# A change to a kernel

A Trainium2 kernel in Tile. Each change is traced through the code before it is run; then its result is given, and at the end why.

## The inputs

From the reference program:

~~~python
D_MODEL = 1024
BATCH = 1
SEQ = 1024
DEPTH = 1
GRID_W = 64
CTX_LEN = 256
SSD_HEADS = 16
SSD_HEAD_DIM = 64
SSD_INNER = SSD_HEADS * SSD_HEAD_DIM
SSD_GROUPS = 2
SSD_STATE = 128
SSD_CONV = 5
SSD_CHUNK = 128
SSD_XBC = SSD_INNER + 2 * SSD_GROUPS * SSD_STATE
SSD_COLS = SSD_XBC + 2 * SSD_HEADS
FFT_GROUPS = 4
FFT_GROUP_DIM = 128
FFT_WIDTH = FFT_GROUPS * FFT_GROUP_DIM
GMLP_GROUPS = 4
GMLP_GROUP_DIM = 128
GMLP_WIDTH = GMLP_GROUPS * GMLP_GROUP_DIM
GMLP_CHUNK = 128
N_BRANCH = 3
D_FF = 2816
FFN_CONV = 3
EPS = 1e-6
OFF_DT = SSD_XBC
OFF_Z = SSD_COLS
OFF_FFT = OFF_Z + SSD_INNER
OFF_GMLP = OFF_FFT + FFT_WIDTH
OFF_GATE = OFF_GMLP + 2 * GMLP_WIDTH
IN_COLS = OFF_GATE + N_BRANCH * D_MODEL
IN_SPLIT = (OFF_DT, OFF_Z, OFF_FFT, OFF_GMLP, OFF_GATE)
kernel_name = "hybrid_ssd_fnet_gmlp_convffn_dit"
_first_inputs = setup_inputs
_narrow_inputs = setup_inputs
~~~

The reference program's inputs, by name, type and shape:

~~~text
x: float32 [1, 1024, 1024]
c: float32 [1, 1024]
ctx: float32 [1, 256, 1024]
c_ctx: float32 [1024]
w_mod: float32 [1, 1024, 6144]
b_mod: float32 [1, 6144]
norm1_w: float32 [1, 1024]
w_in: float32 [1, 1024, 7200]
ssd_conv_w: float32 [1, 5, 1536]
ssd_conv_b: float32 [1, 1536]
ssd_a_log: float32 [1, 2, 16]
ssd_dt_bias: float32 [1, 2, 16]
ssd_d: float32 [1, 16]
ssd_norm_w: float32 [1, 1024]
gmlp_w_s: float32 [1, 4, 128, 128]
gmlp_b_s: float32 [1, 4, 128]
w_ssd_o: float32 [1, 1024, 1024]
w_fft_o: float32 [1, 512, 1024]
w_gmlp_o: float32 [1, 512, 1024]
w_out: float32 [1, 1024, 1024]
norm2_w: float32 [1, 1024]
ffn_w_up: float32 [1, 1024, 5632]
ffn_conv_w: float32 [1, 3, 5632]
ffn_conv_b: float32 [1, 5632]
ffn_w_down: float32 [1, 2816, 1024]
final_norm_w: float32 [1024]
~~~

## The kernel

This version passes the check below. Parts that the changes do not touch are left out, as marked.

~~~python
import math
from contextlib import ExitStack, nullcontext
import concourse.bass as bass
import concourse.tile as tile
from concourse import mybir
from concourse._compat import with_exitstack
F32 = mybir.dt.float32
F32R = mybir.dt.float32r
AF = mybir.ActivationFunctionType
ALU = mybir.AluOpType
AX = mybir.AxisListType
P = 128
D = 1024
KT = D // P
L = 1024
LC = 256
NH = 16
NCH = L // P
D_FF = 2816
NFF = D_FF // P
EPS = 1e-6
NE, NO = 258, 256
GELU_C = 2.0 * math.sqrt(2.0 / math.pi)
# ... lines 24 to 29 stand in the diff
    V, S, G, PE, SY = nc.vector, nc.scalar, nc.gpsimd, nc.tensor, nc.sync
    def pool(name, bufs=1, **kw):
        return tc.alloc_tile_pool(name=name, bufs=bufs, **kw)
    const = pool("const")
    wpool = pool("wpool", bufs=6)
    mpool = pool("mpool", bufs=2)
    hpool = pool("hpool", bufs=16)
    tpool = pool("tpool", bufs=2, side="right")
    pss = pool("pss", bufs=1, space=bass.MemoryType.PSUM)
    psm = pool("psm", bufs=2, space=bass.MemoryType.PSUM)
    dram = pool("dram", space=bass.MemoryType.DRAM)
    def ps_big(name):
        return psm.tile([P, 1024], F32, tag="mm", name=name)
    def ps_small(name, tag="c"):
        return pss.tile([P, 512], F32, tag=tag, name=name)
    def load(shape, src, name, p=None):
        t = (p or const).tile(shape, F32, name=name, tag=name)
        SY.dma_start(t, src)
        return t
    def bc(ap, shape):
        return ap.broadcast_to(shape)
    cvec = load([P, KT, 2], a["cvec"], "cvec")
    mkp = pool("mkp", side="right")
    sp = pool("sp", side="right")
    s2 = pool("s2", bufs=2, side="right")
    ddp = pool("ddp", side="right")
    ctxp = pool("ctxp", side="right")
    cst = load([P, 2, P], a["consts"][:, 0:2, :], "cst")
    ident, ones = cst[:, 0, :], cst[:, 1, :]
    xT = [mpool.tile([P, 4, L], F32, tag="m", name=f"xT{i}") for i in range(2)]
    for k in range(KT):
        SY.dma_start(xT[k // 4][:, k % 4, :], a["xT"][k])
    wm0 = []
    def load_mod(k):
        r = []
        for i in range(2):
            wm = hpool.tile([P, 4, 256], F32, tag="h", name=f"wm{k}{i}")
            SY.dma_start(wm, a["wmod0"][k, :, 4 * i:4 * i + 4, :])
            r.append(wm)
        wm0.append(r)
    bmod = load([P, 48], a["bmod"], "bmod")
    n1w = load([P, KT], a["n1w"], "n1w")
    load_mod(0)
    ctxT = [tpool.tile([P, 4, LC], F32, tag="acc", name=f"ctxT{i}") for i in range(2)]
    for i in range(2):
        SY.dma_start(ctxT[i], a["ctxT"][4 * i:4 * i + 4].rearrange("k p t -> p k t"))
    wraw = {}
    def wload(t):
        wraw[t] = wpool.tile([P, D], F32, tag="w", name=f"wx{t}r")
        SY.dma_start(wraw[t].rearrange("p (k c) -> p k c", k=KT), a["win"][T_XBC + t])
    wload(8)
    load_mod(1)
    wdr = ctxp.tile([P, KT, 32], F32, tag="tmp", name="wdr", bufs=2)
    SY.dma_start(wdr, a["wdt"])
    load_mod(2)
    wload(10)
    for k in range(3, KT):
        load_mod(k)
    cw = load([P, 12, 5], a["convw"], "convw")
    cb_ = load([P, 12], a["convb"], "convb")
    dtb = const.tile([P, 32], F32, name="dtb")
    SY.dma_start(dtb, a["dtbias"].partition_broadcast(P))
    aneg = const.tile([P, 32], F32, name="aneg")
    SY.dma_start(aneg, a["alog"].partition_broadcast(P))
    msk = load([P, 2, P], a["consts"][:, 2:4, :], "msk", mkp)
    mge, mle = msk[:, 0, :], msk[:, 1, :]
    expo = const.tile([P, 16], F32, name="expo")
    V.memset(expo, -0.5)
    sc_ = const.tile([P, KT, 2], F32, name="silc")
    S.activation(sc_, cvec, AF.Tanh, scale=0.5)
    V.scalar_tensor_tensor(sc_, sc_, 1.0, cvec, op0=ALU.add, op1=ALU.mult)
    V.tensor_scalar(sc_, sc_, 0.5, None, op0=ALU.mult)
    csp = const.tile([P, KT, 4], F32R, name="csp")
    S.activation(csp[:, :, 0:2], sc_, AF.Copy)
    V.tensor_tensor(csp[:, :, 2:4], sc_, csp.bitcast(F32)[:, :, 0:2], op=ALU.subtract)
    sel = const.tile([4, 2], F32, name="sel")
    V.tensor_tensor(sel, ident[0:4, 0:2], ident[0:4, 2:4], op=ALU.add)
    def late_consts():
        r = [load(sh, a[n], n) for sh, n in (([P, KT], "n2w"), ([P, KT], "nfw"), ([P, KT], "ssdd"), ([P, KT], "ssdn"),
                                             ([P, 44, 3], "fconvw"), ([P, 44], "fconvb"))]
        return r
    def wsplit(src, shape, name, lo_eng=None, raw=None):
# ... lines 112 to 119 left out
        S.activation(h, r, AF.Copy)
        (lo_eng or G).tensor_tensor(l, r, h.bitcast(F32), op=ALU.subtract)
# ... lines 122 to 126 left out
    def mm3(outs, w, xs, nk, start=True, stop=True, k0=0):
        wh, wl = w
        for k in range(nk):
            xh, xl = xs(k0 + k)
            st, sp = start and k == 0, stop and k == nk - 1
            for o, sl in outs:
                PE.matmul(o, wh[:, k, :], xh[:, sl], start=st, stop=False)
            for o, sl in outs:
                PE.matmul(o, wh[:, k, :], xl[:, sl], start=False, stop=False)
            for o, sl in outs:
                last_op["mm"] = PE.matmul(o, wl[:, k, :], xh[:, sl], start=False, stop=sp)
    def f32(t):
        return t.bitcast(F32)
    def halves(ps):
        return [(ps[:, 0:512], slice(0, 512)), (ps[:, 512:1024], slice(512, 1024))]
    def split(src, hi, lo, lo_eng=None):
        S.activation(hi, src, AF.Copy)
        return (lo_eng or G).tensor_tensor(lo, src, hi.bitcast(F32), op=ALU.subtract)
    last_op = {}
    def rstd_bcast(ss, n, dim, out, diag, tags, name, scale=1.0):
# ... lines 147 to 149 left out
        G.tensor_tensor(r_[:, 0:n], v_[:, 0:n], expo[:, 0:n], op=ALU.pow)
        for i, tg in enumerate(tags):
# ... lines 152 to 158 left out
            if out is not None:
                S.activation(out[:, 512 * i:512 * i + w_], ps[:, 0:w_], AF.Copy)
# ... lines 161 to 165 left out
    qx = [tpool.tile([P, L], F32, tag=("tmp", "zz")[i], name=f"qx{i}", bufs=1) for i in range(2)]
# ... lines 167 to 174 left out
    V.tensor_tensor(qx[0], qx[0], qx[1], op=ALU.add)
    tok_sums(psx, qx[0], NCH)
    ssx = psx[:, 0:NCH]
    rbx = tpool.tile([P, L], F32, tag="tmp", name="rbx", bufs=1)
    dgx = tpool.tile([P, L], F32, tag="zz", name="dgx", bufs=1)
# ... lines 180 to 189 left out
        V.tensor_tensor(qc[0][j], qc[0][j], qc[1][j], op=ALU.add)
    V.tensor_tensor(qc[0][0], qc[0][0], qc[0][1], op=ALU.add)
# ... lines 192 to 195 left out
    rbc = ctxp.tile([P, LC], F32, tag="acc", name="rbc", bufs=2)
# ... lines 197 to 203 left out
    def mod_rows(k):
        for i in range(2):
# ... lines 206 to 208 left out
            S.activation(wh, wm, AF.Copy)
            (G if i == 0 and k > 1 else V).tensor_tensor(wl, wm, f32(wh), op=ALU.subtract)
# ... lines 211 to 216 left out
    Hr = [dram.tile([P, L], F32, name=f"Hr{k}") for k in range(KT)]
# ... lines 218 to 220 left out
    for k in range(KT):
# ... lines 222 to 234 left out
        V.scalar_tensor_tensor(xk, xk, Al, rbx, op0=ALU.mult, op1=ALU.mult)
        last_op["hh"] = S.activation(hh[k], xk, AF.Identity, bias=shl)
        V.scalar_tensor_tensor(hl[k], xk, shl, f32(hh[k]), op0=ALU.add, op1=ALU.subtract)
        raws.append((k, xk, shl))
        ck = ctxT[k // 4][:, k % 4, :]
        V.scalar_tensor_tensor(ck, ck, Ac, rbc, op0=ALU.mult, op1=ALU.mult)
        S.activation(hch[:, k, :], ck, AF.Identity, bias=shc)
        last_op["h"] = V.scalar_tensor_tensor(hcl[:, k, :], ck, shc, f32(hch)[:, k, :],
                                              op0=ALU.add, op1=ALU.subtract)
    for k, xk, shl in raws:
        S.activation(xk, xk, AF.Identity, bias=shl)
# ... lines 246 to 248 left out
        V.tensor_scalar(cw, cw, 0.5, None, op0=ALU.mult)
        V.tensor_scalar(cb_, cb_, 0.5, None, op0=ALU.mult)
# ... lines 251 to 254 left out
    def conv5(ps, n, t, acc):
        S.activation(acc, ps, AF.Identity, bias=cb_[:, t:t + 1], scale=cw[:, t, 2:3])
        for j in (1, 3, 0, 4):
            o = j - 2
            lo, hi = max(0, -o), min(n, n - o)
            V.scalar_tensor_tensor(acc[:, lo:hi], ps[:, lo + o:hi + o], cw[:, t, j:j + 1], acc[:, lo:hi],
                                   op0=ALU.mult, op1=ALU.add)
    def silu_half(dst, acc, tmp):
        S.activation(tmp, acc, AF.Tanh)
        V.scalar_tensor_tensor(dst, tmp, 1.0, acc, op0=ALU.add, op1=ALU.mult)
    def dt_chain(src, n, pl, nm, keep):
# ... lines 266 to 276 left out
        S.activation(w, w, AF.Exp, scale=-1.0)
        V.tensor_scalar(r, w, 2.0, None, op0=ALU.add)
        V.reciprocal(r, r)
        V.tensor_tensor(w, w, r, op=ALU.mult)
        V.tensor_tensor(t2, w, w, op=ALU.mult)
# ... lines 282 to 284 left out
        V.scalar_tensor_tensor(q, q, 1.0, w, op0=ALU.add, op1=ALU.mult)
        V.tensor_scalar(u, u, 0.0, None, op0=ALU.max)
        dt = keep.tile(sh, F32, name="dt" + nm, tag="dt" + nm)
        V.scalar_tensor_tensor(dt, q, 2.0, u, op0=ALU.mult, op1=ALU.add)
        la = tl("la")
        V.tensor_tensor(la, dt, bc(aneg.unsqueeze(1), sh), op=ALU.mult)
# ... lines 291 to 303 left out
        V.tensor_tensor(wd, pt3, r, op=ALU.subtract)
        S.activation(wd, wd, AF.Exp)
        V.tensor_tensor(wd, wd, dt, op=ALU.mult)
        S.activation(et, pt3, AF.Exp)
        return dt, cum, wd, et, r
    Std = dram.tile([2, 2, P, 512], F32, name="Std")
    wdt = ctxp.tile([P, KT, 64], F32R, name="wdt")
    S.activation(wdt[:, :, 0:32], wdr, AF.Copy)
    G.tensor_tensor(wdt[:, :, 32:64], wdr, f32(wdt)[:, :, 0:32], op=ALU.subtract)
    def dt_mm(outs, xs):
        for k in range(KT):
            for q in range(2):
                for o, sl in outs:
                    PE.matmul(o, wdt[:, k, :], xs(k)[q][:, sl], start=k + q == 0, stop=k + q == KT)
    def ctx_dt():
        ps = ps_small("psdc", "y")
        dt_mm([(ps[0:64, 0:LC], slice(0, LC))], hc)
        s_ = ctxp.tile([64, LC], F32, tag="acc", name="dtc_s", bufs=2)
        S.activation(s_, ps[0:64, 0:LC], AF.Copy)
        _, _, wd, et, _ = dt_chain(s_, 2, ctxp, "c", ctxp)
        return wd, et
    def latent_dt():
        ps = [ps_small(f"psdl{q}", ("c", "c2")[q]) for q in range(2)]
        dt_mm([(ps[q][0:64, :], slice(512 * q, 512 * q + 512)) for q in range(2)], hx)
        s_ = tpool.tile([64, L], F32, tag="tmp", name="dt_s", bufs=1)
        for q in range(2):
            S.activation(s_[:, 512 * q:512 * q + 512], ps[q][0:64, :], AF.Copy)
        return dt_chain(s_, NCH, ddp, "l", sp)
    cm = []
    def ctx_post(t, ps):
        Xc, Bc = cm[0:2]
        acc_ = ctxp.tile([P, LC], F32, tag="acc", name=f"cacc{t}", bufs=2)
# ... lines 336 to 343 left out
        S.activation(dst, pv, AF.Copy)
    def ctx_tile(t, wt=None):
        wt = wt or win(T_XBC + t, f"wc{t}")
        ps = ps_small(f"psc{t}", ("y", "c")[t % 2])
        mm3([(ps[:, 0:LC], slice(0, LC))], wt, hc, KT)
        ctx_post(t, ps)
    def ctx_state(g):
        Xc, Bc, xws, st = cm
        for d_ in range(2):
# ... lines 353 to 355 left out
            for c in order:
# ... lines 357 to 361 left out
                pss_.append(p_)
# ... lines 363 to 366 left out
    Xd = [dram.tile([NCH, P, 512], F32, name=f"Xd{g}") for g in range(2)]
    Ud = [dram.tile([P, L], F32, name=f"Ud{g}") for g in range(4)]
    Fd = [dram.tile([P, L], F32, name=f"Fd{g}") for g in range(4)]
    yacc, scr = {}, {}
    def xbc_mm(t, ctx_too=False):
# ... lines 372 to 382 left out
        mm3([(pc[:, 0:LC], slice(0, LC))], wt, hc, KT)
        return ps, pc
    def xbc_post(t, ps, dst):
        ac = tpool.tile([P, L], F32, tag="acc", name=f"acc{t}")
        conv5(ps, L, t, ac)
        tm = tpool.tile([P, L], F32, tag="tmp", name=f"tmp{t}", bufs=1)
        silu_half(ac if dst is None else dst, ac, tm)
        return ac
    def tok_major(src, nm, dst, tags=("t", "t")):
        for i in range(2):
# ... lines 393 to 396 left out
            S.activation(dst[:, 4 * i:4 * i + 4, :], p_.rearrange("p (c x) -> p c x", c=4), AF.Copy)
    def f_tile(g):
# ... lines 399 to 401 left out
        f_ = tpool.tile([P, L], F32, tag="tmp", name=f"fs{g}", bufs=1)
        S.activation(f_, ps, AF.Copy)
# ... lines 404 to 407 left out
    def x_tile(g, i, ctx_too=False):
# ... lines 409 to 414 left out
        S.activation(y[:, i, :], ac, AF.Copy, scale=ssdd[:, t:t + 1])
        xt_ = tpool.tile([P, NCH, P], F32, tag="tmp", name=f"xt{t}", bufs=1)
# ... lines 417 to 459 left out
    def state_step(st, X, c, d_, g, Bt):
        o = d_ * 16 + g * 8
        xw = scr[d_, g][:, 512:1024].rearrange("p (h q) -> p h q", h=8)
        G.tensor_tensor(xw, X.rearrange("p (h q) -> p h q", h=8),
# ... lines 464 to 467 left out
        G.tensor_tensor(ns.rearrange("p (h q) -> p h q", h=8), st.rearrange("p (h q) -> p h q", h=8),
# ... lines 469 to 475 left out
    def ssd_group(g, BT, Bt, CT):
        st0 = []
        for d_ in range(2):
            st0.append(s2.tile([P, 512], F32, tag=f"st{d_}", name=f"st{d_}{g}i"))
            SY.dma_start(st0[d_], Std[d_, g])
        stf, stb = st0
        scr[0, g] = tpool.tile([P, L], F32, tag="zz", name=f"scr0{g}", bufs=1)
# ... lines 483 to 488 left out
        S.activation(cbr, pcb.rearrange("p (c q) -> p c q", c=NCH), AF.Copy)
        for c in range(NCH):
# ... lines 491 to 493 left out
            y_off(g, c, 0, stf, CT, G)
# ... lines 495 to 497 left out
            for hg in range(2):
                E = rload(c, 0, g, hg, "rf", "rf")
                rs = rload(c, 1, g, hg, "rs", "rs")
                Gm = s3.tile([P, 4, P], F32, tag="G", name=f"G{g}{c}{hg}")
                for h in range(4):
# ... lines 503 to 506 left out
                    S.activation(Gm[:, h, :], cbm[:, 0, :], AF.Copy, scale=dtl[:, c, f:f + 1])
                S.activation(E, E, AF.Exp)
                for h in range(4):
                    f = g * 8 + hg * 4 + 16 + h
                    S.activation(rs[:, h, :], cbm[:, 1, :], AF.Copy, scale=dtl[:, c, f:f + 1])
# ... lines 512 to 540 left out
    Rd = dram.tile([NCH, 32, P], F32, name="Rd")
# ... lines 542 to 546 left out
    S.activation(Rs_, psr[:, 0:2 * P].rearrange("p (i q) -> p i q", i=2), AF.Copy)
# ... lines 548 to 562 left out
        V.tensor_scalar(ssdn, ssdn, 0.5, None, op0=ALU.mult)
# ... lines 564 to 566 left out
    Sg = [[dram.tile([P, L], F32, name=f"Sg{b}{d}") for d in range(8)] for b in range(3)]
    Gm = [dram.tile([P, L], F32, name=f"Gm{g}") for g in range(4)]
    Uf = [dram.tile([P, NE + NO], F32, name=f"Uf{i}") for i in range(5)]
    psq = [ps_small("psq0", "t"), None]
    def gelu(ps, dst, nm):
        x2 = tpool.tile([P, L], F32, tag="acc", name="x2" + nm)
        S.activation(x2, ps, AF.Square)
        G.tensor_scalar(x2, x2, 0.044715, 1.0, op0=ALU.mult, op1=ALU.add)
        V.tensor_tensor(x2, x2, ps, op=ALU.mult)
        S.activation(x2, x2, AF.Tanh, scale=0.5 * GELU_C)
        V.scalar_tensor_tensor(dst, x2, 1.0, ps, op0=ALU.add, op1=ALU.mult)
    def u_tile(g):
# ... lines 579 to 581 left out
        u_ = tpool.tile([P, L], F32, tag="tmp", name=f"us{g}", bufs=1)
        gelu(ps, u_, f"u{g}")
        SY.dma_start(Ud[g], u_)
    def z_tile(g, i, qz):
# ... lines 586 to 589 left out
        th = tpool.tile([P, L], F32, tag="acc", name=f"th{t}")
        last_op["z"] = S.activation(th, ps, AF.Tanh, scale=0.5)
        V.scalar_tensor_tensor(th, th, 1.0, ps, op0=ALU.add, op1=ALU.mult)
        yv = yacc[g][:, i, :]
        V.tensor_tensor(yv, yv, th, op=ALU.mult)
# ... lines 595 to 597 left out
        q = tpool.tile([P, L], F32, tag="tmp", name=f"yq{t}", bufs=1)
        S.activation(q, yv, AF.Square)
        (G if i % 2 else V).tensor_tensor(qz, qz, q, op=ALU.add)
        if i == 3:
            tok_sums(psq[g], qz, NCH)
    def y_norm(g, tags):
        rb = tpool.tile([P, L], F32, tag="zz", name=f"rby{g}", bufs=1)
        dg = tpool.tile([P, L], F32, tag="tmp", name=f"dgy{g}", bufs=1)
# ... lines 606 to 619 left out
    gp = pool("gp", bufs=2, side="right")
# ... lines 621 to 624 left out
    for g in range(4):
        f_ = fp.tile([P, L], F32, name=f"fT{g}", tag="fT", bufs=2)
        SY.dma_start(f_, Fd[g])
        fT.append(f_)
    tabs = []
    for cs in range(2):
        tb = fp.tile([P, 4, NEO], F32, name=f"tab{cs}", tag="tab", bufs=2)
        SY.dma_start(tb, a["tabl"][cs].rearrange("l p k -> p l k"))
        tabs.append(tb)
    tp = fp.tile([P, 4, 2, 4, 64], F32, name="tp")
    tm_ = fp.tile([P, 4, 2, 4, 64], F32, name="tm")
    for g in range(4):
        psF = [ps_small(f"psF{g}{i}", ("c", "c2")[i]) for i in range(2)]
        for l_ in range(NCH):
            PE.matmul(psF[l_ // 4][:, (l_ % 4) * P:(l_ % 4 + 1) * P], fT[g][:, l_ * P:(l_ + 1) * P], tabc,
                      start=True, stop=True)
        c1 = fp.tile([P, 512], F32, name=f"c1{g}", tag="c1", bufs=2)
        S.activation(c1, psF[0], AF.Copy)
# ... lines 643 to 645 left out
        last_op["F"] = V.tensor_tensor(tm_[:, :, :, g, :], cv, pv, op=ALU.subtract)
    tpf = tp.rearrange("p l s g c -> p l (s g c)")
    tmf = tm_.rearrange("p l s g c -> p l (s g c)")
    for u in (0, 1, 4, 2, 3):
# ... lines 650 to 652 left out
        for par, (tt, c0, n) in enumerate(((tpf, 0, NE), (tmf, NE, NO))):
# ... lines 654 to 657 left out
            S.activation(uh[0:M, c0:c0 + n], ps[0:M, 0:n], AF.Copy)
        SY.dma_start(Uf[u][0:M], uh[0:M])
    fp.release()
    def v_front(g, tag="zz"):
        wsT = gp.tile([P, P], F32, name=f"wsT{g}", tag="wsT")
        SY.dma_start(wsT, a["wsT"][g])
        bsb = gp.tile([P, P], F32, name=f"bsb{g}", tag="bsb")
# ... lines 665 to 668 left out
        with tc.high_priority(offset=CRIT):
            if tag == "acc":
                v_ = tpool.tile([P, L], F32, tag=tag, name=f"vT{g}")
            else:
                v_ = tpool.tile([P, L], F32, tag=tag, name=f"vT{g}", bufs=1)
            gelu(ps, v_, f"v{g}")
        return g, v_, wsT, bsb
    def v_back(g, v_, wsT, bsb):
        vt = tpool.tile([P, NCH, P], F32, tag="tmp", name=f"vt{g}", bufs=1)
        with tc.high_priority(offset=CRIT):
            tok_major(v_, f"v{g}", vt)
            u_ = tpool.tile([P, L], F32, name=f"uT{g}", tag="acc")
# ... lines 681 to 690 left out
    for g in range(1, 4):
        v_back(*v)
        v = v_front(g, "acc" if g == 3 else "zz")
    psq[1] = ps_small("psq1", "c")
    qz = tpool.tile([P, L], F32, tag="zz", name="qz1", bufs=1)
# ... lines 696 to 699 left out
    gp.release()
    HB = 512
    HS = (slice(0, HB), slice(HB, L))
    ORDER = (1, 6, 5, 7, 2, 3, 4)
    wx = pool("wx", bufs=2, side="left")
    xp = pool("xp", bufs=12, side="left")
# ... lines 706 to 708 left out
    def ps4(name):
        return psb.tile([P, HB], F32, tag="m", name=name)
    bt_n = [0]
    def bt_pair(nm, in_x=None):
        i = bt_n[0] % 14
        bt_n[0] += 1
        p_, th_, tl_ = (xp, "x", "x") if (i < 6 if in_x is None else in_x) else (hpool, "h", "h")
        return (p_.tile([P, 2, HB], F32R, tag=th_, name="bh" + nm), p_.tile([P, 2, HB], F32R, tag=tl_, name="bl" + nm))
    def b_tiles(kh, nm, order=ORDER, in_x=None):
        B = {p: [] for p in ORDER}
        T = []
        for i, (p, k) in enumerate((p, k) for p in order for k in range(kh)):
            if i % 2 == 0:
                T.append(bt_pair(f"{nm}{i // 2}", None if in_x is None else p in in_x))
            h, l = T[-1]
            B[p].append((h[:, i % 2, :], l[:, i % 2, :]))
# ... lines 725 to 727 left out
    def build(src, kh, nm, e1=None, e2=None):
        B, T = b_tiles(kh, nm)
        np_ = kh // 2
        e1, e2 = e1 or V, e2 or V
        def put(p, kp, ap, eng):
            h, l = T[ORDER.index(p) * np_ + kp]
            split(ap, h, l, eng)
        def tt(tag, x, y, op, kp, n_):
            t = tpool.tile([P, 2, HB], F32, tag=tag, name=f"T{n_}{nm}{kp}", bufs=1)
            V.tensor_tensor(t, x, y, op=op)
            return t
        for kp in range(np_):
            b11, b12, b22 = src(0, kp, 0), src(0, kp, 1), src(1, kp, 1)
            put(1, kp, b11, e1)
            t1 = tt("tmp", b12, b11, ALU.subtract, kp, 1)
            put(5, kp, t1, e1)
            t2 = tt("zz", b22, t1, ALU.subtract, kp, 2)
            put(6, kp, t2, e2)
        for kp in range(np_):
            b11, b12, b21, b22 = src(0, kp, 0), src(0, kp, 1), src(1, kp, 0), src(1, kp, 1)
            put(2, kp, b21, e2)
            t3 = tt("tmp", b22, b12, ALU.subtract, kp, 3)
            put(7, kp, t3, e1)
            t4 = tt("zz", b21, b11, ALU.subtract, kp, 4)
            V.tensor_tensor(t4, t4, t3, op=ALU.subtract)
# ... lines 753 to 756 left out
    def weight_tools(src0, src1, kh, nm, on_v=()):
# ... lines 758 to 766 left out
        def put(p, ap):
            t = wpool.tile([P, 2, n], F32R, tag="w", name=f"w{p}{nm}")
            S.activation(t[:, 0, :], ap, AF.Copy)
            (V if p in on_v else G).tensor_tensor(t[:, 1, :], ap, f32(t)[:, 0, :], op=ALU.subtract)
# ... lines 771 to 779 left out
    def seven_weights(src0, src1, kh, nm, on_v):
        raw, s_, put = weight_tools(src0, src1, kh, nm, on_v)
        w = {}
        with tc.high_priority(offset=PRE):
# ... lines 784 to 788 left out
            s2_ = s_(2, s1_, a11, ALU.subtract)
# ... lines 790 to 792 left out
            w[7] = put(7, s_(3, a11, a21, ALU.subtract))
            w[4] = put(4, a22)
            w[3] = put(3, s_(4, a12, s2_, ALU.subtract, s2_))
        return w
    def keep(dst, ps):
        with tc.high_priority(offset=CRIT):
            S.activation(dst, ps, AF.Copy)
# ... lines 800 to 802 left out
    def unit_steps(src0, src1, kh, B, consume, nm, side=None, on_v=()):
# ... lines 804 to 810 left out
        p1 = s1p.tile([P, HB], F32, tag="p1", name="p1" + nm)
# ... lines 812 to 814 left out
        U = tpool.tile([P, L], F32, tag="acc", name="U" + nm)
# ... lines 816 to 838 left out
    def sum_steps(src0, src1, kh, B, consume, nm, on_v=()):
# ... lines 840 to 875 left out
    def last_two(args, first, on_v=()):
        st = []
        for src0, src1, kh, B, consume, nm in args:
            raw, s_, put = weight_tools(src0, src1, kh, nm + "a", on_v)
            with tc.high_priority(offset=PRE):
# ... lines 881 to 883 left out
                w = {1: put(1, a11)} if 1 in first else {6: put(6, s_(2, s1_, a11, ALU.subtract))}
                w7 = put(7, s_(3, a11, a21, ALU.subtract))
# ... lines 886 to 888 left out
            p1 = s1p.tile([P, HB], F32, tag="p1", name="p1" + nm)
            U = tpool.tile([P, L], F32, tag="acc", name="U" + nm)
# ... lines 891 to 903 left out
            st.append((Z, Y, p1, u2, u3))
        yield
        for (src0, src1, kh, B, consume, nm), (Z, Y, p1, u2, u3) in zip(args, st):
            raw, s_, put = weight_tools(src0, src1, kh, nm + "b", on_v)
            with tc.high_priority(offset=PRE):
# ... lines 909 to 913 left out
                s2_ = s_(2, s_(1, a21, a22, ALU.add), a11, ALU.subtract)
# ... lines 915 to 917 left out
                w3 = put(3, s_(4, a12, s2_, ALU.subtract, s2_))
# ... lines 919 to 967 left out
    def sum_by_halves(src0, src1, kh, B, consume, nm, on_v=()):
# ... lines 969 to 972 left out
        with tc.high_priority(offset=PRE):
# ... lines 974 to 977 left out
            s2_ = s_(2, s_(1, a21, a22, ALU.add), a11, ALU.subtract)
            w6 = put(6, s2_)
            w7 = put(7, s_(3, a11, a21, ALU.subtract))
# ... lines 981 to 995 left out
        with tc.high_priority(offset=PRE):
# ... lines 997 to 999 left out
            s2_ = s_(5, s1_, raw(11, 0, 0), ALU.subtract)
            V.tensor_tensor(s2_, raw(12, 0, 1), s2_, op=ALU.subtract)
# ... lines 1002 to 1011 left out
    xt = [(xp.tile([P, 2, HB], F32R, tag="x", name=f"tx{i}"), xp.tile([P, 2, HB], F32R, tag="x", name=f"ty{i}"))
          for i in range(6)]
    for k in range(4):
        lo, hi = HS
        for p, (hs_, kk) in ((1, (lo, k)), (2, (lo, k + 4)), (3, (hi, k + 4)), (4, (hi, k))):
            Bh[p].append((hh[kk][:, hs_], hl[kk][:, hs_]))
        for j, p in enumerate((6, 5, 7)):
            h, l = xt[2 * j + k // 2]
            Bh[p].append((h[:, k % 2, :], l[:, k % 2, :]))
    for k in range(4):
        def blk(q, kk, h):
            t = wx.tile([P, HB], F32, tag="rw", name=f"Hb{q}{k}", bufs=5)
            SY.dma_start(t, Hr[kk][:, HS[h]])
            return t
        def diff(q, x, y, o=None):
            o = o if o is not None else wx.tile([P, HB], F32, tag="ws", name=f"H{q}{k}", bufs=3)
            V.tensor_tensor(o, x, y, op=ALU.subtract)
# ... lines 1029 to 1031 left out
        split(t1, *Bh[5][k], G)
        t2 = diff(2, b22, t1)
        split(t2, *Bh[6][k], V)
        t3 = diff(3, b22, b12)
        split(t3, *Bh[7][k], G)
        b21 = blk(21, k + 4, 0)
        t4 = diff(4, b21, t2, s1p.tile([P, HB], F32, tag="p1", name=f"H4{k}") if k < 2 else b21)
        with tc.issue_after(last_op["z"].ins):
            split(t4, *Bh[4][k], V)
# ... lines 1041 to 1046 left out
    def load_gates(b, d):
        r = []
        for q in range(2):
            t = tpool.tile([P, L], F32, tag=("tmp", "zz")[q], name=f"sg{b}{d}{q}", bufs=1)
            SY.dma_start(t, Sg[b][d + 4 * q])
            r.append(t)
        return r
    mod2 = const.tile([P, 2, 4, KT], F32, name="mod2")
    def modulation():
        cr = tpool.tile([P, D], F32, tag="zz", name="crow", bufs=1)
        SY.dma_start(cr, a["crow"].partition_broadcast(P))
        ct = tpool.tile([P, D], F32, tag="tmp", name="ctanh", bufs=1)
        S.activation(ct, cr, AF.Tanh, scale=0.5)
# ... lines 1060 to 1092 left out
    V.scalar_tensor_tensor(A2, A2, 1.0, n2w, op0=ALU.add, op1=ALU.mult)
# ... lines 1094 to 1098 left out
    def mview(d, hs=slice(0, L)):
# ... lines 1100 to 1108 left out
    def wpair(src, nm, raw=None):
        if raw is None:
            raw = wx.tile([P, HB], F32, tag="rw", name=f"r{nm}", bufs=5)
            SY.dma_start(raw.rearrange("p (k c) -> p k c", c=P), src)
        t = wpool.tile([P, 2, HB], F32R, tag="w", name=f"p{nm}")
        S.activation(t[:, 0, :], raw, AF.Copy)
        G.tensor_tensor(t[:, 1, :], raw, f32(t)[:, 0, :], op=ALU.subtract)
        v = t.rearrange("p q (k c) -> p q k c", c=P)
        return v[:, 0], v[:, 1]
    def upack(nm, tag):
        ta = xp.tile([P, 3, NE], F32R, tag=tag, name=f"Ua{nm}")
        tb = xp.tile([P, 2 * NE + NO], F32R, tag=tag, name=f"Ub{nm}")
        t_ = xp.tile([P, 4, NO], F32R, tag=tag, name=f"Uc{nm}")
# ... lines 1122 to 1125 left out
    for u in range(5):
# ... lines 1127 to 1129 left out
        for par, (c0, n) in enumerate(((0, NE), (NE, NO))):
            split(r_[0:M, c0:c0 + n], Uh[par][u][0:M], Ul[par][u][0:M], V)
    w64 = hpool.tile([4, D], F32, name="w64", tag="h")
    SY.dma_start(w64, a["w64"])
    w64h = xp.tile([4, D], F32R, name="w64h", tag="x")
    w64l = xp.tile([4, D], F32R, name="w64l", tag="x")
    split(w64, w64h, w64l, V)
    PAIRS = (0, 4, 1, 5, 2, 6, 3, 7)
    for d in PAIRS:
        sg = tpool.tile([P, L], F32, tag="acc", name=f"sf{d}")
        SY.dma_start(sg, Sg[1][d])
        with tc.high_priority(offset=PRE):
# ... lines 1142 to 1145 left out
            V.tensor_tensor(we[:, 1], wr[:, 0], wr[:, 1], op=ALU.subtract)
            wh, wl = wpair(None, f"wfd{d}", we.rearrange("p a b c -> p (a b c)"))
        ds = slice(d * P, (d + 1) * P)
        pa = [ps4(f"pa{d}{i}") for i in range(2)]
        pb = [ps_small(f"pb{d}{i}", ("c", "c2")[i]) for i in range(2)]
        for par, n in enumerate((NE, NO)):
            o, q = [(pa[par][:, 0:n], slice(0, n))], [(pb[par][:, 0:n], slice(0, n))]
# ... lines 1153 to 1157 left out
        bs = xp.tile([P, NEO], F32, tag="x", name=f"bs{d}")
        S.activation(bs[:, 0:NE], pb[0][:, 0:NE], AF.Copy)
        S.activation(bs[:, NE:NEO], pb[1][:, 0:NO], AF.Copy)
        zz = xp.tile([P, L], F32, tag="x", name=f"zz{d}")
        V.tensor_tensor(zz[:, 0:513:2], pa[0][:, 0:257], bs[:, 0:257], op=ALU.subtract)
        V.tensor_tensor(zz[:, 1:512:2], pa[1][:, 0:256], bs[:, NE:NEO], op=ALU.subtract)
        V.tensor_tensor(zz[:, 1022:513:-2], pa[0][:, 1:256], bs[:, 1:256], op=ALU.add)
        V.tensor_tensor(zz[:, 1023:512:-2], pa[1][:, 0:256], bs[:, NE:NEO], op=ALU.add)
        V.tensor_tensor(zz, zz, sg, op=ALU.mult)
        G.tensor_tensor(mview(d), mview(d), zz, op=ALU.add)
    gh, gl = [], []
    for g in range(4):
        t = tpool.tile([P, L], F32, tag=("tmp", "zz")[g % 2], name=f"gm{g}", bufs=1)
        SY.dma_start(t, Gm[g])
        gh.append(hpool.tile([P, L], F32R, tag="h", name=f"gh{g}"))
        gl.append(hpool.tile([P, L], F32R, tag="h", name=f"gl{g}"))
        split(t, gh[g], gl[g], V)
    mh, ml = {}, {}
    for i, d in enumerate(PAIRS):
        sg = tpool.tile([P, L], F32, tag=("tmp", "zz")[i % 2], name=f"sg2{d}", bufs=1)
# ... lines 1178 to 1184 left out
        (G if i < 5 else V).tensor_tensor(mview(d), mview(d), sg, op=ALU.add)
        p_, th_, tl_ = (hpool, "h", "h") if d < 4 else (xp, "x", "x")
        mh[d] = p_.tile([P, L], F32R, tag=th_, name=f"mh{d}")
        ml[d] = p_.tile([P, L], F32R, tag=tl_, name=f"ml{d}")
        split(mview(d), mh[d], ml[d], V)
    xl = [mpool.tile([P, 4, L], F32, tag="m", name=f"xl{i}") for i in range(2)]
    Xs = [dram.tile([P, L], F32, name=f"Xs{d}") for d in range(8)]
    def xlv(d, hs=slice(0, L), t=None):
# ... lines 1193 to 1195 left out
    def add_sq(qa, xv, d, h, src, g_, nm, qt, direct, engs):
        last_op["V"] = V.scalar_tensor_tensor(xv, src, g_, xv, op0=ALU.mult, op1=ALU.add)
        if d < 2:
            S.activation(qa[:, d, :], xv, AF.Square)
            return []
        q = qt(f"q{nm}{d}{h}")
        last_op["S"] = S.activation(q, xv, AF.Square)
        if d in direct:
            return [q]
        last_op["G"] = engs[d % 2].tensor_tensor(qa[:, d % 2, :], qa[:, d % 2, :], q, op=ALU.add)
        return []
    def part_norm(qs, n, nm, tags, rb, dg):
        ps = ps_small("pn" + nm, tags[0])
        nt = n // P
        for i, q in enumerate(qs):
            tok_sums(ps, q, nt, nt * i)
        ss = const.tile([P, NCH], F32, name=f"ss{nm}", tag="ssy", bufs=2)
        V.tensor_reduce(ss[:, 0:nt], ps[:, 0:nt * len(qs)].rearrange("p (q t) -> p t q", t=nt), axis=AX.X, op=ALU.add)
        return rstd_bcast(ss[:, 0:nt], nt, float(D), rb, dg, (tags[1],), nm)
    B2, T2 = b_tiles(4, "h", (1, 2, 6, 5, 7, 3, 4), (1, 5, 7))
    def put2(p, kp, ap, eng):
        h, l = T2[p][kp]
        split(ap, h, l, eng)
    def pr(q, kp, h):
        return xl[q][:, 2 * kp:2 * kp + 2, HS[h]]
    def tt(tag, x, y, nm):
        t = tpool.tile([P, 2, HB], F32, tag=tag, name=nm, **({} if tag == "acc" else {"bufs": 1}))
        order.append(V.tensor_tensor(t, x, y, op=ALU.subtract))
        return t
    order = []
    def h2_norm(ks, hf, rb):
        for k in ks:
            xv = xlv(k, HS[hf])
            V.scalar_tensor_tensor(xv, xv, A2[:, k:k + 1], rb, op0=ALU.mult, op1=ALU.mult)
            S.activation(xv, xv, AF.Identity, bias=sh2[:, k:k + 1])
    def h2_first(hf):
        hs = HS[hf]
        qa = tpool.tile([P, 2, HB], F32, tag="tmp", name=f"qn{hf}", bufs=1)
        for d in range(8):
            with tc.high_priority(offset=PRE):
                wt = [wpair(a["wout"][d, :, 4 * q:4 * q + 4], f"wo{hf}{d}{q}") for q in range(2)]
            ps = ps4(f"pso{hf}{d}")
            for q in range(2):
                mm3([(ps, hs)], wt[q], lambda k: (mh[k], ml[k]), 4, start=q == 0, stop=q == 1, k0=4 * q)
            qs = add_sq(qa, xlv(d, hs), d, hf, ps, g1[:, d:d + 1], "n",
                        lambda n_: tpool.tile([P, HB], F32, tag="acc", name=n_), (7,), (V, V))
            SY.dma_start(Xs[d][:, hs], xlv(d, hs))
        rb = tpool.tile([P, HB], F32, tag="zz", name=f"rbn{hf}", bufs=1) if hf == 0 else None
        dg = tpool.tile([P, HB], F32, tag="acc", name=f"dgn{hf}")
        with tc.high_priority(offset=CHAIN):
            ps = part_norm([qa[:, 0], qa[:, 1]] + qs, HB, f"n{hf}", ("t", "y"), rb if hf == 0 else None, dg)
        return rb if hf == 0 else ps
    rb2 = h2_first(0)
    for q in range(2):
        for kp in range(2):
            h2_norm((4 * q + 2 * kp, 4 * q + 2 * kp + 1), 0, rb2)
            put2(1 + q, kp, pr(q, kp, 0), V)
    rb2 = h2_first(1)
    def h2_half():
        for q, p in ((1, 3), (0, 4)):
            for kp in range(2):
                h2_norm((4 * q + 2 * kp, 4 * q + 2 * kp + 1), 1, rb2)
                put2(p, kp, pr(q, kp, 1), V)
    def h2_rest():
        t2 = []
        for kp in range(2):
            t1 = tt(("tmp", "zz")[kp], pr(0, kp, 1), pr(0, kp, 0), f"hT1{kp}")
            t2.append(tt("acc", pr(1, kp, 1), t1, f"hT2{kp}"))
            put2(5, kp, t1, G)
            put2(6, kp, t2[kp], V)
        for kp in range(2):
            t3 = tt(("tmp", "zz")[kp], pr(1, kp, 1), pr(0, kp, 1), f"hT3{kp}")
            put2(7, kp, t3, G)
            V.tensor_tensor(t2[kp], pr(1, kp, 0), t2[kp], op=ALU.subtract)
            put2(4, kp, t2[kp], V)
    def conv3(ps, t, ac):
        S.activation(ac, ps, AF.Identity, bias=fcb[:, t:t + 1], scale=fcw[:, t, 1:2])
        p3, a3 = ps.rearrange("p (r w) -> p r w", w=64), ac.rearrange("p (r w) -> p r w", w=64)
        V.scalar_tensor_tensor(a3[:, :, 1:64], p3[:, :, 0:63], fcw[:, t, 0:1], a3[:, :, 1:64],
                               op0=ALU.mult, op1=ALU.add)
# ... lines 1276 to 1281 stand in the diff
            q, gt = j % 2, gts[j // 2]
            if r == 1:
                conv3(src, NFF + j, gt[:, 2 * q + h, :])
            else:
                if j < 2:
                    aas[j, h] = s1p.tile([P, HB], F32, tag="p1", name=f"aa{j}{h}")
                elif h == 0:
                    aa = tpool.tile([P, L], F32, tag="tmp", name=f"aa{j}", bufs=1)
                    aas[j, 0], aas[j, 1] = aa[:, HS[0]], aa[:, HS[1]]
                conv3(src, j, aas[j, h])
                S.activation(aas[j, h], aas[j, h], AF.Silu)
            if (j, h) in met:
                V.tensor_tensor(gt[:, 2 * q + h, :], gt[:, 2 * q + h, :], aas[j, h], op=ALU.mult)
            met.add((j, h))
        args = (a["wup"][j], a["wup"][NFF + j], 4, B2, consume, f"up{j}")
        if j >= NFF - 2:
            return args
        return plain_steps(*args, ((None,) * 4, (None, "c2", "t", "y"))[j]) if j < 2 else unit_steps(*args, on_v=(2, 3))
    def gate_tile(jp):
        gts[jp] = mpool.tile([P, 8, HB], F32, tag="m", name=f"gt{jp}")
    pre = [up_unit(j) for j in range(2)]
    gate_tile(0)
    next(pre[0])
    with tc.issue_after(last_op["PE"].ins):
        next(pre[0])
        next(pre[1])
    h2_half()
    next(pre[0])
    next(pre[1])
    next(pre[1])
    h2_rest()
    un[0] += un[0] % 2
    def gate_sums(jp):
        gt = gts[jp]
        if jp == NFF // 2 - 1:
            SY.dma_start(Gd[jp][:, 0:4, :], gt[:, 0:4, :])
            return
        V.tensor_tensor(gt[:, 4, :], gt[:, 1, :], gt[:, 0, :], op=ALU.subtract)
# ... lines 1320 to 1327 stand in the diff
            if j % 2 == 0:
                gate_tile(j // 2)
            yield up_unit(j)
    def with_sums(units):
        for j, u in enumerate(units, 2):
            def steps(j=j, u=u):
# ... lines 1334 to 1342 stand in the diff
    gate_sums(NFF // 2 - 1)
    WHERE = {1: 0, 6: 5, 5: 4, 7: 6, 2: 2, 3: 3, 4: 7}
    j0 = 0
    for ci, kc in enumerate(FF_CHUNKS[:-1]):
        kh = kc // 2
        B = {p: [] for p in ORDER}
# ... lines 1349 to 1364 stand in the diff
                SY.dma_start(xlv(d, t=xf), Xs[d])
        def down_unit(d, halves):
            def consume(r, h, src):
                dd = d + 4 * r
                xv = xlv(dd, HS[h], xf)
                V.scalar_tensor_tensor(xv, src, g2[:, dd:dd + 1], xv, op0=ALU.mult, op1=ALU.add)
            args = (a["wdn"][d, :, j0:j0 + kc, :], a["wdn"][d + 4, :, j0:j0 + kc, :], kh, B, consume, f"d{ci}{d}")
            return (sum_by_halves if halves else sum_steps)(*args, on_v=(3, 4))
        if ci < len(FF_CHUNKS) - 2:
            run_units(down_unit(d, False) for d in range(4))
        else:
            tail = [down_unit(d, True) for d in range(4)]
        j0 += kc
    def hl_tile(src, shape, nm, eng):
        r = xp.tile(shape, F32, tag="x", name="r" + nm)
        SY.dma_start(r, src)
        h = xp.tile(shape, F32R, tag="x", name="h" + nm)
        l = xp.tile(shape, F32R, tag="x", name="l" + nm)
        split(r, h, l, eng)
        return h, l
    gx = [hl_tile(Gd[j0 // 2][:, 2 * q:2 * q + 2, :], [P, 2, HB], f"gx{q}", V) for q in range(2)]
    wd = [hl_tile(a["wdn"][4 * q:4 * q + 4, :, j0:, :].rearrange("d p k c -> p d k c"), [P, 4, 2, P], f"wd{q}", G)
          for q in range(2)]
    SEG = (slice(0, 512), slice(512, 768), slice(768, 1024))
    sums, rbf = {}, {}
    def last_products(i):
        hs = SEG[i]
        n = hs.stop - hs.start
        qa = xp.tile([P, 2, n], F32, tag="x", name=f"qf{i}")
        qs = []
        for d in range(8):
            ps = ps4(f"psf{i}{d}")[:, 0:n]
            wh, wl = (t[:, d % 4] for t in wd[d // 4])
            mm3([(ps, hs)], (wh, wl), lambda k: tuple(t.rearrange("p a b -> p (a b)") for t in gx[k]), 2)
            qs += add_sq(qa, xlv(d, hs, xf), d, i, ps, g2[:, d:d + 1], "f",
                         lambda n_: xp.tile([P, n], F32, tag="x", name=n_), ((7,), (6, 7), (4, 5, 6, 7))[i],
                         ((G, V), (G, G), (V, V))[i])
        sums[i] = [qa[:, 0], qa[:, 1]] + qs
    def last_norm(i):
        n = SEG[i].stop - SEG[i].start
        rb = xp.tile([P, n], F32, tag="x", name=f"rbf{i}")
        dg = xp.tile([P, n], F32, tag="x", name=f"dgf{i}")
        with tc.high_priority(offset=CHAIN):
            rbf[i] = (rb, part_norm(sums[i], n, f"f{i}", ("t", ("y", "c", "c2")[i]), None, dg))
    def last_out(i):
        rb, ps = rbf[i]
        hs = SEG[i]
        S.activation(rb, ps, AF.Copy)
        g0 = 4 if i == 0 else 6
        for k in (*range(g0, 8), *range(g0)):
            xv = xlv(k, hs, xf)
            if k >= g0:
                S.activation(xv, xv, AF.Copy, scale=nfw[:, k:k + 1])
                G.tensor_tensor(xv, xv, rb, op=ALU.mult)
            else:
                last_op["out"] = V.scalar_tensor_tensor(xv, xv, nfw[:, k:k + 1], ps, op0=ALU.mult, op1=ALU.mult)
            if k % 2:
                SY.dma_start(a["out"][k - 1:k + 1, :, hs].rearrange("k p t -> p k t"),
                             xf[k // 4][:, k % 4 - 1:k % 4 + 1, hs])
    def staggered(n):
        for i in range(n + len(tail) - 1):
            for q in range(n):
                if 0 <= i - q < len(tail):
                    next(tail[i - q])
    staggered(3)
    last_products(0)
    last_norm(0)
    staggered(2)
    last_out(0)
    with tc.issue_after(last_op["PE2"].ins):
        last_products(1)
    last_norm(1)
    last_products(2)
    with tc.issue_after(last_op["V"].ins), tc.issue_after(last_op["S"].ins):
        last_out(1)
    with tc.issue_after(last_op["out"].ins):
        last_norm(2)
    last_out(2)
    s1p.release()
    tpool.release()
    xp.release()
# ... lines 1446 to 1452 left out
    dram.release()
# ... lines 1454 to 1458 left out
def _tables():
# ... lines 1460 to 1467 left out
    l_ = np.arange(512)
    k_ = np.concatenate([np.arange(0, 513, 2), [512], np.arange(1, 512, 2)])
    ang = 2.0 * np.pi * (np.outer(l_, k_) % L) / L
# ... lines 1471 to 1475 left out
def prepare(i):
# ... lines 1477 to 1514 left out
    order, j0 = [], 0
    for kc in FF_CHUNKS:
        order += list(range(j0, j0 + kc, 2)) + list(range(j0 + 1, j0 + kc, 2))
        j0 += kc
    r["wdn"] = _blocks(i["ffn_w_down"][0], NFF)[:, :, order, :]
# ... lines 1520 to 1533 left out
~~~

## The check

Each version is built for the chip and then run in the instruction-level simulator with its race detector on. The run must end, and the outputs must be finite and agree with the reference within bounds. A version can fail by a data race, a semaphore race, a deadlock, NaN or inf, wrong values, a read of memory that it has not written, or a refusal by the build. The simulator fills memory that was never written with NaN and refuses most reads of bytes that still belong to an earlier tile. Tile gives a tile its slot at its first write; tiles of one tag take their slots in the order in which the code first writes them, while other ready work may be reordered; a deadlock over slots is found when the kernel is built.

## Change 1, to the kernel above

~~~diff
--- before.py
+++ after.py
@@ -24,6 +24,7 @@
 T_XBC, T_Z, T_F, T_U, T_V, T_G = 0, 12, 20, 24, 28, 32
 PRE, CRIT, CHAIN = 250, 200, 700
 FF_CHUNKS = (6, 6, 4, 4, 2)
+PARTS = (0, 1, 2, 6, 7, 8, 9)
 @with_exitstack
 def hybrid_block_kernel(ctx: ExitStack, tc: tile.TileContext, a, dbg=None):
     nc = tc.nc
@@ -1276,6 +1277,7 @@
         V.scalar_tensor_tensor(a3[:, :, 0:63], p3[:, :, 1:64], fcw[:, t, 2:3], a3[:, :, 0:63],
                                op0=ALU.mult, op1=ALU.add)
     Gd = [dram.tile([P, 8, HB], F32, name=f"Gd{i}") for i in range(NFF // 2)]
+    Gl = {i: dram.tile([P, 8, HB], F32, name=f"Gl{i}") for i in PARTS}
     gts, aas, met = {}, {}, set()
     def up_unit(j):
         def consume(r, h, src, spare):
@@ -1320,8 +1322,19 @@
         V.tensor_tensor(gt[:, 5, :], gt[:, 3, :], gt[:, 4, :], op=ALU.subtract)
         V.tensor_tensor(gt[:, 6, :], gt[:, 3, :], gt[:, 1, :], op=ALU.subtract)
         V.tensor_tensor(gt[:, 7, :], gt[:, 2, :], gt[:, 5, :], op=ALU.subtract)
+        if jp in PARTS:
+            return
         SY.dma_start(Gd[jp][:, 0, :], gt[:, 0, :])
         SY.dma_start(Gd[jp][:, 2:8, :], gt[:, 2:8, :])
+    def gate_parts(jp):
+        gt = gts[jp]
+        for s0, n in ((0, 1), (2, 2), (4, 2), (6, 2)):
+            sl = slice(s0, s0 + n)
+            h_ = tpool.tile([P, 2, HB], F32R, tag="acc", name=f"gp{jp}{s0}")
+            S.activation(h_[:, 0:n, :], gt[:, sl, :], AF.Copy)
+            V.tensor_tensor(gt.bitcast(F32R)[:, sl, :], gt[:, sl, :], f32(h_)[:, 0:n, :], op=ALU.subtract)
+            SY.dma_start(Gd[jp][:, sl, :], f32(h_)[:, 0:n, :])
+            SY.dma_start(Gl[jp][:, sl, :], gt[:, sl, :])
     gate_sums(0)
     def up_stage():
         for j in range(2, NFF - 2):
@@ -1334,9 +1347,13 @@
                 for n_, _ in enumerate(u):
                     if n_ == 2 and j % 2:
                         gate_sums(j // 2)
+                    if n_ == 2 and j % 2 == 0 and j // 2 - 1 in PARTS:
+                        gate_parts(j // 2 - 1)
                     yield
             yield steps()
     run_units(with_sums(up_stage()))
+    if NFF // 2 - 2 in PARTS:
+        gate_parts(NFF // 2 - 2)
     gate_tile(NFF // 2 - 1)
     for _ in last_two([up_unit(j) for j in (NFF - 2, NFF - 1)], (1, 5, 7), on_v=(2, 3)):
         pass
@@ -1349,16 +1366,22 @@
         seq = [(p, k) for p in ORDER for k in range(kh)]
         for i in range(0, len(seq), 2):
             m = min(2, len(seq) - i)
-            r = xp.tile([P, 2, HB], F32, tag="x", name=f"gr{ci}{i}")
-            for q in range(m):
-                p, k = seq[i + q]
-                SY.dma_start(r[:, q, :], Gd[j0 // 2 + k][:, WHERE[p], :])
+            parts = j0 // 2 in PARTS
+            r = None if parts else xp.tile([P, 2, HB], F32, tag="x", name=f"gr{ci}{i}")
             p_, th_, tl_ = (xp, "x", "x") if i < 8 and ci < 3 else (hpool, "h", "h")
             h_ = p_.tile([P, 2, HB], F32R, tag=th_, name=f"gh{ci}{i}")
             l_ = p_.tile([P, 2, HB], F32R, tag=tl_, name=f"gl{ci}{i}")
             for q in range(m):
-                B[seq[i + q][0]].append((h_[:, q, :], l_[:, q, :]))
-            split(r[:, 0:m, :], h_[:, 0:m, :], l_[:, 0:m, :], G if i % 6 == 4 else V)
+                p, k = seq[i + q]
+                B[p].append((h_[:, q, :], l_[:, q, :]))
+                jk, w = j0 // 2 + k, WHERE[p]
+                if parts:
+                    SY.dma_start(f32(h_)[:, q, :], Gd[jk][:, w, :])
+                    SY.dma_start(f32(l_)[:, q, :], Gl[jk][:, w, :])
+                else:
+                    SY.dma_start(r[:, q, :], Gd[jk][:, w, :])
+            if not parts:
+                split(r[:, 0:m, :], h_[:, 0:m, :], l_[:, 0:m, :], G if i % 6 == 4 else V)
         if ci == 0:
             xf = [mpool.tile([P, 4, L], F32, tag="m", name=f"xf{i}") for i in range(2)]
             for d in (0, 4, 1, 5, 2, 6, 3, 7):
~~~

### Trace

1. Hunks in order.
 - `PARTS` names seven gate tiles: 0, 1, 2, 6, 7, 8, 9.
 - `Gl` adds one DRAM tile [P, 8, HB] per member.
 - `gate_sums` returns before its two stores for members.
 - `gate_parts` is new: four trips, `tpool` tag "acc", in-place writes to `gt` (`mpool` tag "m"), and stores to `Gd` and `Gl`.
 - `with_sums` calls it at even j with `n_ == 2`. One more call, for tile 9, follows `run_units`.
 - The chunk loader drops `r` (tag "x") and the on-chip `split` for members, and loads `h_` and `l_` by DMA.

2. Do the chunks match `PARTS`? With `FF_CHUNKS = (6, 6, 4, 4, 2)`, j0 is 0, 6, 12, 16, 20 and `j0 // 2` is 0, 3, 6, 8, 10.
 - Chunk 0 reads tiles 0, 1, 2, all members.
 - Chunk 1 reads 3, 4, 5, none of them members.
 - Chunk 2 reads 6, 7 and chunk 3 reads 8, 9, all members.
 - Chunk 4 reads `Gd[10]` through `gx`, and 10 is not a member.
 The test on the first tile of a chunk therefore speaks for every `jk` in it, and no `Gl[jk]` key is missing.

3. Is each member processed exactly once? `up_stage` runs j = 2 to 19. Even j gives `j // 2 - 1` = 0 at j = 2, 1 at j = 4, 6 at j = 14 and 8 at j = 18. Tile 9 would need j = 20, which the range lacks. `if NFF // 2 - 2 in PARTS: gate_parts(NFF // 2 - 2)` supplies it. Seven members, seven calls.

4. Are all read slots stored? `WHERE` reads 0, 5, 4, 6, 2, 3, 7. The trips (0, 1), (2, 2), (4, 2), (6, 2) store slots 0, 2-3, 4-5 and 6-7 in both DRAM tensors. For the members, slot 1 is stored nowhere and read nowhere. In the first trip only `h_[:, 0:1, :]` is written, and only that half is subtracted and stored, so the unwritten half is never read.

5. Are the sums finished before the parts? `gate_sums(0)` stands before `up_stage`. `gate_sums(1)` is issued in unit 3 and `gate_parts(1)` in unit 4, at the same `n_`. `gate_sums(9)` is in unit 19, ahead of the call after `run_units`. The body of `run_units` is left out, but its name and use run units in sequence or in a forward stagger. In either, unit 3 reaches its third step before unit 4 does. The sums read slots 0 to 3 unsplit, and all of them precede the in-place writes.

6. In-place subtraction: `V.tensor_tensor(gt.bitcast(F32R)[:, sl, :], gt[:, sl, :], f32(h_)[:, 0:n, :], ...)`. Output and first input are the same addresses, both four bytes wide, at equal step. The Trainium skill's vector page warns that partially overlapping operands go wrong in a 2-port mode. `tensor_tensor` has no such mode, and the overlap here is exact. V reads `h_`, so it follows S, which read `gt` for `h_`. The `Gl` store reads `gt` after V, through the tracked tile. All operands are SBUF and start at partition 0, which is legal for S and V.

7. Does anything still need the unsplit gates? For members the old `Gd` stores are gone. `consume` writes slots 2q+h of `gts[j // 2]`, and unit 2jp+2 already writes tile jp+1. No later printed read of `gt[jp]` exists.

8. Slots of tag "m" (two). `gts[2]` is first written in unit 4, and `gate_parts(0)` is in unit 2. `gts[8]` is first written in unit 16, and `gate_parts(6)` is in unit 14. `gts[10]` needs the slot of `gts[8]`, whose last use is in unit 18, before `last_two`. `xf0` and `xf1` take the slots of tiles 9 and 10, and both end before the chunk loop. In each of these pairs the tile's last use precedes its successor's first write.

9. Slots of tag "acc" (two, 4096 bytes per partition). `h_` is 2·512·4 = 4096 bytes, the same as `U`, so the pool does not grow. Could `h_` and `U` wait on each other? `h_` for tile jp needs only `gate_sums(jp)`, hence the consumers of unit 2jp+1, whose `U`, where it has one, was written earlier. A `U` still live from unit 2jp+2 feeds tile jp+1, which sits in the other "m" slot and was freed by `gate_parts(jp-1)`. None of its readers needs a later `h_`. Each `h_` ends with its own V read and its store. `last_two` holds two `U` at once, but they are written after the four `h_` of tile 9 and need only those stores. No cycle is found. The interior of `unit_steps` is left out, so its exact lifetimes are not traced.

10. Tags "x" and "h" in the loader. Chunk 0 has 7·3 = 21 entries, so 11 pairs. Four pairs use "x" (8 of 12 slots) and seven use "h" (14 of 16). Without `r`, demand on "x" falls. Chunk 2 has 14 entries, 7 pairs: 8 "x" and 6 "h". Chunk 3 has 7 pairs, all "h", 14 slots. At i = 20 in chunk 0, m = 1 and only index 0 is loaded and appended to `B`, so the other half is never read.

11. The removed `split` was the writer of `h_` and `l_`. Their new writers are two DMAs per q, covering both tiles for every appended view. `f32(h_)` as a destination and F32 `Gd` as a source have equal dtypes. This matters because a float32r destination counts as a cast, and the skill's DMA page confines casts to GpSimd. The stores likewise use `f32(h_)` and F32 `gt`. No SY transfer casts.

12. Do the loaded bits remain valid F32R operands? `h_` came from `S.activation` into F32R and the low part from V into F32R, both rounded as in `split`. DMA copies bytes, so the matmul meets the same values as before. Whether a builder check wants the writer of an F32R matmul operand to be typed F32R, the Trainium skill does not say. No printed line loads such an operand by DMA, so this stays open as a risk rather than a fault.

13. DRAM ordering. `Gd` and `Gl` are tiles of the `dram` pool, so each load is made to wait for the store's completion, as the old `Gd` round trip did. The skill says one queue alone would not give that order; here the tracked dependency does. Four transfers per pair add time only.

14. Weighing: coverage, order, slots and dtypes close. The riskiest new access is the F32-typed DMA into `h_` and `l_` that F32R matmuls then read. The line that closes its values is the F32R output of `gate_parts` on S and V. The forecast is a pass, with a build refusal over F32R operand provenance as the main alternative and a slot cycle on "acc" behind it.

Verdict before the run: it passes the check (chance of passing: 69 in 100).

### Result

The version passed the check. It also gave the right result on a Trainium2 chip.

## Why change 1 passed

A near version produced NaN or inf:

~~~text
NonfiniteError: Gd9_9464 has 65536 nan elements, 100%
~~~

From that version to this one:

~~~diff
--- before.py
+++ after.py
@@ -1353,4 +1353,6 @@
             yield steps()
     run_units(with_sums(up_stage()))
+    if NFF // 2 - 2 in PARTS:
+        gate_parts(NFF // 2 - 2)
     gate_tile(NFF // 2 - 1)
     for _ in last_two([up_unit(j) for j in (NFF - 2, NFF - 1)], (1, 5, 7), on_v=(2, 3)):
~~~

The easiest break is coverage of the DRAM round trip. For every tile in `PARTS`, `gate_sums` now returns before its stores, so `gate_parts` is the only writer of `Gd[jp]` and `Gl[jp]`. The loader for the chunk at `j0 // 2` = 8 reads `Gd[8]` and `Gd[9]` regardless.

The loop in `up_stage` stops at j = 19. The call guarded by `j % 2 == 0 and j // 2 - 1 in PARTS` therefore reaches tiles 0, 1, 2, 6, 7 and 8. Tile 9 would need j = 20. The lines `if NFF // 2 - 2 in PARTS:` and `gate_parts(NFF // 2 - 2)` cover it.

The near version lacks exactly those two lines, and its run reports `Gd9_9464 has 65536 nan elements, 100%`. That is 128 · 512, one slot of [P, HB] as `Gd[jk][:, w, :]` reads it, wholly unwritten. `Gl[9]` would be unwritten too; the message does not name it.

The deciding rule is that every slot read must have been stored. It follows from the code, with the check's NaN fill making a miss visible. Values stay right because S and V write the high and low parts as F32R and same-dtype DMAs copy the bytes. The passing run on simulator and chip agrees.

The trace in hindsight. Step 3 decided it: it found that tile 9 needs j = 20 and named the call that supplies it. Its list of loop calls omits tile 2 at j = 6 and tile 7 at j = 16, though the total of seven is right.

Step 9 is false in "was freed by gate_parts(jp-1)". For jp = 6 there is no `gate_parts(5)`, and the slot is freed by the stores in `gate_sums(5)`. For jp = 0 there is no earlier gate tile. The conclusion stands.

The result settles, for these loads from `Gd` and `Gl`, the doubt of step 12 about DMA-written F32R operands, and that of step 9 about an "acc" cycle. Steps 5 and 9 rested on the left-out bodies of `run_units` and `unit_steps`.

To carry over. When a change moves stores out of a function into a call made one pipeline step later, list the indices that the loop really reaches and check that the last one has its own call after the loop, for every slot read back.
